# A change to a kernel

A Trainium2 kernel in raw Bass. Each change is traced through the code before it is run; then its result is given, and at the end why.

## The inputs

From the reference program:

~~~python
D_MODEL = 1024
BATCH = 1
SEQ = 1024
DEPTH = 1
D_MIX = D_MODEL
RET_WIDTH = D_MIX // 2
RET_HEADS = 4
RET_HEAD_DIM = RET_WIDTH // RET_HEADS
RET_CHUNK = 128
ROPE_BASE = 10000.0
SSM_WIDTH = D_MIX - RET_WIDTH
SSM_GROUP = 16
SSM_GROUPS = SSM_WIDTH // SSM_GROUP
SSM_STATE = 64
DT_MIN = 1e-3
DT_MAX = 1e-1
D_FF = 4 * D_MODEL
NORM_EPS = 1e-6
IN_COLS = 4 * RET_WIDTH + SSM_WIDTH
_first_inputs = first_inputs
CTX_LEN = 256
GRID_W = 64
D_SSM = D_MODEL
SSM_HEADDIM = 64
SSM_HEADS = D_SSM // SSM_HEADDIM
SSM_GROUPS_2 = 2
D_STATE = 128
D_CONV = 5
CHUNK = 128
D_POOL = D_MODEL
POOL_WINDOWS = (2, 4, 8, 16)
POOL_GROUP = D_POOL // len(POOL_WINDOWS)
D_MIX_2 = D_SSM + D_POOL
D_XBC = D_SSM + 2 * SSM_GROUPS_2 * D_STATE
D_IN_PROJ = D_SSM + D_XBC + 2 * SSM_HEADS + D_POOL
D_FF_2 = 4 * D_MODEL
EPS = 1e-6
IN_SPLITS = (D_SSM, D_SSM + D_XBC, D_SSM + D_XBC + 2 * SSM_HEADS)
_first_inputs_2 = second_inputs
_narrow_inputs = second_inputs
_drawn_inputs = setup_inputs
def setup_inputs(seed=0):
    out = dict(first_inputs(seed))
    for name, value in second_inputs(seed + 1).items():
        if name != "x":
            out[name + "_2"] = value
    return out
def setup_inputs(seed=0):
    import zlib
    import numpy as np
    out = dict(_drawn_inputs(seed))
    spreads = {}
    factors = {}
    for name, (base, spread) in spreads.items():
        noise = np.random.default_rng([zlib.crc32(name.encode()), seed]).standard_normal(out[name].shape)
        drawn = base * np.exp(spread * noise) if base else spread * noise
        out[name] = __import__('jax').numpy.asarray(drawn.astype(out[name].dtype))
    for name, factor in factors.items():
        out[name] = (out[name] * factor).astype(out[name].dtype)
    return out
~~~

## The kernel

This version passes the check below. Parts that the changes do not touch are left out, as marked.

~~~python
import math
from contextlib import ExitStack
import numpy as np
import concourse.bass as bass
from concourse import mybir
from concourse.alu_op_type import AluOpType as ALU
F32 = mybir.dt.float32
F32R = mybir.dt.float32r
I32 = mybir.dt.int32
ACT = mybir.ActivationFunctionType
P = 128
D_MODEL = 1024
SEQ = 1024
KT = D_MODEL // P
NC = SEQ // P
# ... lines 16 to 27 left out
GPT = GROUPS // FT
GT = GPT // 2
D_FF = 4096
HID = 4
# ... lines 32 to 34 left out
CTX = 256
CC = CTX // P
TOK2 = CTX + SEQ
SSM_HEADS = 16
HDIM = 64
NGRP = 2
HPG = SSM_HEADS // NGRP
XBC_TILES = 12
TAPS = 5
GRID_W = 64
# ... lines 45 to 51 stand in the diff
PI2_B = float((np.float32(TWO_PI - 6.28125).view(np.uint32) & np.uint32(0xFFFFF000)).view(np.float32))
PI2_C = TWO_PI - PI2_A - PI2_B
PI_LOW = 3.1415925
VEC = {}
_at = 0
for _name, _n in (("mix_pre", KT), ("mix_post", KT), ("mlp_pre", KT), ("mlp_post", KT), ("gn", HEADS),
# ... lines 58 to 77 left out
MLP_TILES = (MLP_STEPS + 2) * STEP_TILES
ADA_TILES = 48
XBC_END = P1_TILES + P2_TILES + MLP_TILES + XBC_TILES
UZ_END = XBC_END + 2 * KT
# ... lines 82 to 86 left out
    def link(self, ins):
        self.n += 1
        ins.then_inc(self.sem, 1)
        self.eng.wait_ge(self.sem, self.base + self.n)
# ... lines 91 to 99 left out
def bc(ap, dim, n):
    ap = ap.unsqueeze(dim)
    shape = list(ap.shape)
    shape[dim] = n
    return ap.broadcast_to(shape)
class Kit:
    pass
def placed(nc, ctx, k, names=""):
    at = [k.low_at]
    def sb(name, shape, dt=F32, high=False):
        size = -(-4 * math.prod(shape[1:]) // LINE) * LINE
        if high or at[0] + size > k.low_at + LOW_BYTES:
            sb.at = nc.sbuf_base
            return ctx.enter_context(nc.sbuf_tensor(name + names, shape, dt))
        sb.at, at[0] = at[0], at[0] + size
        return nc.alloc_sbuf_tensor_at(name + names, shape, dt, offset=sb.at)
    return sb
def open_kit(nc, ctx, d):
    k = Kit()
    def sb(name, shape, dt=F32):
        return ctx.enter_context(nc.sbuf_tensor(name, shape, dt))
    def sem(name):
        return ctx.enter_context(nc.semaphore(name))
    k.wstream = d.wstream
    k.ps = ctx.enter_context(nc.psum_tensor("ps", [P, 8, HALF], F32))
# ... lines 125 to 138 left out
    k.a_at = nc.sbuf_base
    assert k.a_at % LINE == 0
    k.a_hi, k.a_lo = sb("a_hi", [P, KT, SEQ], F32R), sb("a_lo", [P, KT, SEQ], F32R)
    k.w_loaded = [sem("w_loaded0"), sem("w_loaded1")]
    k.w_high, k.w_split, k.tile_done, k.zeroed = sem("w_high"), sem("w_split"), sem("tile_done"), sem("zeroed")
    k.pair_free = [sem("pair_free0"), sem("pair_free1")]
# ... lines 145 to 157 left out
def stream_split(pool, k, first, last):
    for n in range(first, last):
        s = n % 2
        pool.wait_ge(k.w_loaded[s], (n // 2 + 1) * 16)
        if n >= 2:
            pool.wait_ge(k.tile_done, n - 1)
        pool.tensor_copy(k.w_hi[:, s, :], k.w_raw[:, s, :]).then_inc(k.w_high, 1)
        pool.wait_ge(k.w_high, n + 1)
        pool.tensor_tensor(k.w_lo[:, s, :], k.w_raw[:, s, :], k.w_hi[:, s, :].bitcast(F32),
                           ALU.subtract).then_inc(k.w_split, 1)
# ... lines 168 to 173 left out
        ins = pe.matmul(o, w_lo, a_hi[:, c], start=False, stop=last)
    return ins
def tile_products(pe, k, s, hi, lo, outs, kts=KT, at=0, kt0=0, opens=True, closes=True):
    for kt in range(kts):
        c = slice(at + kt * P, at + (kt + 1) * P)
        ins = products(pe, k.w_hi[:, s, c], k.w_lo[:, s, c], hi[:, kt0 + kt, :], lo[:, kt0 + kt, :], outs,
                       opens and kt == 0, closes and kt == kts - 1)
    return ins
def both_halves(k, s):
    return [(k.ps[:, 2 * s + h, :], slice(h * HALF, (h + 1) * HALF)) for h in range(2)]
def gemm(pe, k, n, s, uses, hi, lo, outs=None):
    pe.wait_ge(k.w_split, n + 1)
    pe.wait_ge(k.pair_free[s], uses)
    tile_products(pe, k, s, hi, lo, outs or both_halves(k, s)).then_inc(k.tile_done, 1)
def phase1(nc, k, d):
    with ExitStack() as ctx:
        sb = placed(nc, ctx, k)
        def sem(name):
            return ctx.enter_context(nc.semaphore(name))
# ... lines 193 to 239 left out
        X = [k.ps[:, 4:6, :], k.ps[:, 6:8, :]]
        Xf = [x.rearrange("p a b -> p (a b)") for x in X]
        pair = [k.ps[:, 2 * s:2 * s + 2, :].rearrange("p a b -> p (a b)") for s in range(2)]
# ... lines 243 to 249 left out
        def _(sp):
# ... lines 251 to 275 left out
        def _(pool):
# ... lines 277 to 282 left out
        def _(pe):
            pe.wait_ge(k.w_split, 1)
            pe.wait_ge(ones_set, 2)
            for kt in range(KT):
                pe.wait_ge(h_split, kt + 1)
                ins = tile_products(pe, k, 0, h_hi, h_lo, both_halves(k, 0), kts=1, at=kt * P, kt0=kt,
                                    opens=kt == 0, closes=kt == KT - 1)
# ... lines 290 to 316 left out
            def tile_half(i, t, part):
# ... lines 318 to 321 left out
                ins = tile_products(pe, k, s, h_hi, h_lo, both_halves(k, s), kts=KT // 2, at=part * (KT // 2) * P,
                                    kt0=part * (KT // 2), opens=part == 0, closes=part == 1)
# ... lines 324 to 383 left out
            def step(i):
# ... lines 385 to 442 left out
                y_out = [X[region(i, SSM_Y)][:, g % 2, (g // 2) * P:(g // 2 + 1) * P] for g in range(GPT)]
# ... lines 444 to 465 left out
        def _(act):
# ... lines 467 to 606 left out
        def _(dve):
# ... lines 608 to 872 left out
    w.a_hi, w.a_lo = k.a_hi, k.a_lo
    w.g = sb("g", [P, 2 * HID, SEQ], F32R, high=True)
    w.gf = nc.alloc_sbuf_tensor_at(f"gf_{name}", [P, 2 * HID, SEQ], F32, offset=sb.at)
# ... lines 876 to 879 left out
    w.tmp = sb("tmp", [P, 2, SEQ], high=True)
    w.acc = sb("acc", [P, SEQ], high=True)
    w.col, w.rcol = sb("col", [P, 2 * NC]), sb("rcol", [P, 2 * NC])
    return w
def signals(nc, ctx, stage, names):
    return {n: ctx.enter_context(nc.semaphore(f"{stage}_{n}")) for n in names.split()}
# ... lines 886 to 888 left out
def half_of(h):
    return slice(h * HALF, (h + 1) * HALF)
# ... lines 891 to 893 left out
    def __init__(self, nc, ctx, name, k, w, gain, following=None, loads=False):
# ... lines 895 to 898 left out
        self.sq, self.added, self.sums, self.root, self.inv, self.row = (
            s[n] for n in ("sq", "added", "sums", "root", "inv", "row"))
# ... lines 901 to 1021 left out
def one_block(nc, *parts):
    with nc.Block() as block:
        @block.sync
        def _(sp):
# ... lines 1026 to 1028 left out
        def _(pool):
# ... lines 1030 to 1032 left out
        def _(pe):
# ... lines 1034 to 1036 left out
        def _(act):
# ... lines 1038 to 1040 left out
        def _(dve):
            for part in parts:
                part.vector(dve)
def output_halves_pe(pe, k, turn, n0, parts, ready=None):
    def half_tile(h, m, part):
        n, q = n0 + h * KT + m, m % 2
        hi, lo, kt0 = parts[part]
# ... lines 1048 to 1050 left out
        ins = tile_products(pe, k, q, hi, lo, [(k.ps[:, 2 * q + h, :], half_of(h))], kts=KT // 2, at=part * (KT // 2) * P,
                            kt0=kt0, opens=part == 0, closes=part == 1)
# ... lines 1053 to 1135 left out
def phase2(nc, ctx, k, d, w, turn):
# ... lines 1137 to 1140 left out
    X, Xf = aux(k)
    pair = [k.ps[:, 2 * q:2 * q + 2, :].rearrange("p a b -> p (a b)") for q in range(2)]
    g_hi, g_lo = k.a_hi[:, HEADS:KT, :], k.a_lo[:, HEADS:KT, :]
    raw, sq, gate, yc = k.norm_parts
# ... lines 1145 to 1221 left out
        tt = dve.tensor_tensor
# ... lines 1223 to 1252 left out
def modulations(dve, k, ch, later):
    a, _ = VEC["b_ada"]
# ... lines 1255 to 1260 left out
        ch.link(dve.scalar_tensor_tensor(out=k.mod[:, m, :], in0=k.md[:, first:first + KT, who], scalar=1.0,
                                         in1=k.vecs[:, slice(*VEC[norm])], op0=ALU.add, op1=ALU.mult))
# ... lines 1263 to 1266 left out
def mlp_phase(nc, ctx, k, d, w, base, name, before, turn, ada=False, out=None, ahead=False):
# ... lines 1268 to 1276 left out
    X, Xf = aux(k)
    pair = [k.ps[:, 2 * q:2 * q + 2, :].rearrange("p a b -> p (a b)") for q in range(2)]
# ... lines 1279 to 1310 left out
    def tensor(pe):
# ... lines 1312 to 1337 left out
        def half_step(first, h, other):
            n0, g0 = tile_base(first, h), hidden_uses(first, h)
            cols = half_of(h)
            for t in range(HID):
# ... lines 1342 to 1345 left out
                for kt in range(KT):
                    if first and t == 0:
                        pe.wait_ge(before.lo, h * KT + kt + 1)
                    ins = tile_products(pe, k, q, w.a_hi, w.a_lo, outs, kts=1, at=kt * P, kt0=kt, opens=kt == 0,
                                        closes=kt == KT - 1)
# ... lines 1351 to 1390 left out
        def first_half_ahead(n, q):
            pe.wait_ge(k.w_split, n + 1)
            pe.wait_ge(k.pair_free[q], n // 2)
            for kt in range(KT):
                pe.wait_ge(turn.lo, kt + 1)
                tile_products(pe, k, q, w.a_hi, w.a_lo, [(k.ps[:, 3 * q, :], half_of(0))], kts=1, at=kt * P, kt0=kt,
                              opens=kt == 0, closes=kt == KT - 1)
# ... lines 1398 to 1407 left out
    def scalar(act):
# ... lines 1409 to 1415 left out
        def columns_summed(i):
            act.wait_ge(ada_done, i)
            sums = X[1][:, 0, 0:3 * P].rearrange("p (m t c) -> p t m c", m=3, t=HID)
# ... lines 1419 to 1522 left out
    def vector(dve):
        ch = Chain(dve, s["chain"])
        tt = dve.tensor_tensor
        def half_step(first, h, other, own):
# ... lines 1527 to 1529 left out
            def square(t):
                dve.wait_ge(k.pair_free[t % 2], (n0 + t) // 2 + 1)
                tmp = w.tmp[:, t % 2, cols]
# ... lines 1533 to 1593 left out
        def weighted(i, t, who, at, first_sum):
            done = at * KT if at < HID else HID * KT + (at - HID) * 2 * KT
            dve.wait_ge(ada_in[at % 2], i * (ROUND_TILES // 2 * 16) + (at // 2 + 1) * 16)
            for kt in range(KT):
                for c in range(who):
                    sums, weights = ada_sum[:, t, first_sum + c, :], ada_w[at % 2][:, kt * P:(kt + 1) * P]
# ... lines 1600 to 1639 left out
ALL_C = NC + CC
# ... lines 1641 to 1656 left out
    v.a_hi, v.a_lo = k.a_hi, k.a_lo
    v.tok = sb("tok", [P, ALL_C, (XBC_TILES - 2) * P])
    v.bc = sb("bcT", [P, 4, TOK2])
    v.l_rows, v.x_rows = sb("l_rows", [P, SEQ], F32R), sb("x_rows", [P, SEQ])
# ... lines 1661 to 1663 left out
    v.e_tot, v.w_st = sb("e_tot", [P, ALL_C, 32]), sb("w_st", [P, ALL_C, 32])
    v.rows = sb("head_rows", [P, 80])
    v.own = sb("own_weight", [P, NC, SSM_HEADS])
    return v
def phase4(nc, k, d, v):
    with ExitStack() as ctx:
        def sb(n, shape, dt=F32):
            return ctx.enter_context(nc.sbuf_tensor(n, shape, dt))
# ... lines 1672 to 1675 left out
        sums = sb("sums4", [P, NC, 2, 2, 2, SSM_HEADS], F32R)
# ... lines 1677 to 1690 left out
        acc = raw[:, 0:CTX]
# ... lines 1692 to 1702 left out
        def _(sp):
# ... lines 1704 to 1709 left out
        def _(pool):
            stream_split(pool, k, B0 + 2, XBC_END + 2)
        @block.tensor
        def _(pe):
# ... lines 1714 to 1809 left out
        def _(act):
# ... lines 1811 to 1893 left out
        def _(dve):
# ... lines 1895 to 1922 left out
            def steps():
# ... lines 1924 to 1945 left out
                tt(dta[:, :, :], dt[:, :, :], bc(v.rows[:, 32:64], 1, ALL_C), ALU.mult).then_inc(s["chain"], 1)
# ... lines 1947 to 1949 left out
            def convolve(i, q, tap, bias, evacuated, cols=CONV_COLS):
                out = cv[:, q, 0:cols]
                dve.wait_ge(s["raw_ready"], i + 1)
                dve.wait_ge(k.pair_free[q], evacuated)
# ... lines 1954 to 1974 left out
            stt(out=v.w_st[:, :, :], in0=k.ps[:, 7, 0:320].rearrange("p (c h) -> p c h", h=32), scalar=1.0 * D_MODEL,
                in1=v.acs[:, :, :], op0=ALU.mult, op1=ALU.subtract).then_inc(s["dt_done"], 1)
            first_tiles(2)
            dve.wait_ge(s["evac_ready"], 2)
            tt(v.w_st[:, :, :], v.w_st[:, :, :], dt[:, :, :], ALU.mult).then_inc(s["e_ready"], 1)
# ... lines 1980 to 1982 left out
            for g in range(NGRP):
                for c0, c1, home in own_bc[g]:
                    tt(home, v.bc[:, g, c0 * P:c1 * P], v.bc[:, NGRP + g, c0 * P:c1 * P], ALU.mult).then_inc(s["own_in"], 1)
# ... lines 1986 to 2008 left out
            for g in range(NGRP):
                hs = slice(g * HPG, (g + 1) * HPG)
                rear = slice(SSM_HEADS + g * HPG, SSM_HEADS + (g + 1) * HPG)
                ch.link(tt(v.own[:, :, hs], dt[:, 0:NC, rear], bc(own_sums[:, g * NC:(g + 1) * NC], 2, HPG), ALU.mult))
            ch.link(stt(out=v.own[:, :, :], in0=v.own[:, :, :], scalar=1.0 * D_MODEL,
                        in1=bc(v.rows[:, 64:64 + SSM_HEADS], 1, NC), op0=ALU.mult, op1=ALU.add))
            dve.wait_ge(s["sums_rows"], 1)
            kind = [v.consts[:, SC_T + m:SC_T + m + 1] for m in range(3)]
            ts(v.x_rows[:, :], regions[1][:, 0:SEQ], kind[0], kind[1], ALU.mult, ALU.add).then_inc(s["chain"], 1)
            ts(v.l_rows[:, :], regions[1][:, 0:SEQ], kind[2], kind[0], ALU.mult, ALU.add).then_inc(s["chain"], 1)
            ch.n += 2
            dve.wait_ge(s["chain"], ch.base + ch.n)
def phase5(nc, k, d, v):
# ... lines 2022 to 2029 stand in the diff
        spare = v.tok[:, NC:ALL_C, :].rearrange("p a b -> p (a b)")
        state_f = v.bc[:, :, SEQ:TOK2]
        u_pad = big[:, 0:2, :].rearrange("p a (r c) -> p (a r) c", c=GRID_W)
        u_mid = u_pad[:, EDGE:EDGE + ROWS, :]
        back_tmp = big[:, 2, :]
        area = big[:, 3, :].rearrange("p (r c) -> p r c", r=ROWS)
        sums_r = spare[:, 0:(ROWS + 2 * EDGE) * GRID_W].rearrange("p (r c) -> p r c", c=GRID_W)
        sums_c = spare[:, 0:ROWS * (GRID_W + 2 * EDGE)].rearrange("p (r c) -> p r c", r=ROWS)
# ... lines 2038 to 2053 stand in the diff
        BWD_JOBS = 2
# ... lines 2055 to 2060 stand in the diff
        def values(c):
            return heads(v.tok[:, c, VAL:VAL + D_MODEL])
        def per_head(buf, c, r, n=HDIM):
            return bc(buf[:, c, SSM_HEADS * r:SSM_HEADS * (r + 1)], 2, n)
        @block.sync
        def _(sp):
# ... lines 2067 to 2084 stand in the diff
        def _(pe):
            def add_state(out, c, weighed=xw):
                for g in range(NGRP):
                    ins = pe.matmul(out[:, g, :], v.tok[:, c, g * P:(g + 1) * P], weighed[:, g * HALF:(g + 1) * HALF],
                                    start=True, stop=True)
                ins.then_inc(s["x_done"], 1)
            def ctx_states(first, cs):
                for m, c in enumerate(cs):
                    pe.wait_ge(s["xw_ready"], first + m + 1)
                    pe.wait_ge(x_free[m], first // 2)
                    add_state(X[m], c, ctx_values[first + m])
            def off(q, c):
                for g in range(NGRP):
                    ins = pe.matmul(X[q][:, g, :], v.bc[:, NGRP + g, c * P:(c + 1) * P], state[:, g * HALF:(g + 1) * HALF],
                                    start=True, stop=True)
                ins.then_inc(s["x_done"], 1)
            ctx_states(0, (NC, NC + 1))
            ctx_states(CC, (ALL_C - 1, ALL_C - 2))
            for i in range(NC):
                c = NC - 1 - i
                pe.wait_ge(x_free[0], back // 2 + i)
                pe.wait_ge(x_free[1], back // 2 + i)
# ... lines 2107 to 2134 stand in the diff
                pe.wait_ge(s["w_ready"], NGRP * i + g + 1)
                for h in range(g * HPG, (g + 1) * HPG):
                    cols = slice(h % HPG * P, (h % HPG + 1) * P)
                    ins = pe.matmul(Xf[(i + 1) % 2][:, h * HDIM:(h + 1) * HDIM], big[:, i % 2 * NGRP + g, cols],
                                    v.tok[:, i, VAL + h * HDIM:VAL + (h + 1) * HDIM], start=False, stop=True,
                                    skip_group_check=True)
                return ins
            def forward(i):
                y_at, st_at = (i + 1) % 2, i % 2
                pe.wait_ge(s["state_ready"], i + 1)
                for g in range(NGRP):
                    ins = pe.matmul(X[y_at][:, g, :], v.bc[:, NGRP + g, here(i)], state[:, half_of(g)], start=True, stop=True)
# ... lines 2147 to 2169 stand in the diff
            for i in range(NC):
# ... lines 2171 to 2177 stand in the diff
        @block.scalar
        def _(act):
            def load_area(g):
                act.dma_start(big[:, 3, :], d.pool_area[g, :, :]).then_inc(s["area_in"], 16)
# ... lines 2182 to 2254 stand in the diff
        def _(dve):
            ch = Chain(dve, s["chain"])
            tt = dve.tensor_tensor
            def weigh(c, r, out=xw[:, :]):
                tt(heads(out), values(c), per_head(v.w_st, c, r), ALU.mult).then_inc(s["xw_ready"], 1)
            def sum_state(c, r, q):
                ch.link(tt(heads(state[:, :]), heads(state[:, :]), per_head(v.e_tot, c, r), ALU.mult))
                tt(state[:, :], state[:, :], Xf[q], ALU.add).then_inc(x_free[q], 1)
            def from_ctx(r, cs, jobs):
                for m, c in enumerate(cs):
                    dve.wait_ge(s["x_done"], jobs + m + 1)
                    if m == 0:
                        dve.tensor_copy(state[:, :], Xf[0]).then_inc(x_free[0], 1)
                        dve.wait_ge(x_free[0], (jobs + 2) // 2)
                    else:
                        sum_state(c, r, m)
                        dve.wait_ge(x_free[m], (jobs + 2) // 2)
            def pool_tile(i):
# ... lines 2273 to 2279 stand in the diff
                    while span < width:
                        size = n + width - 2 * span
                        dst = sums if 2 * span < width else last
                        start = at if dst is not last or last is sums else EDGE
                        ch.link(tt(part(dst, start, size), part(src, at, size), part(src, at + span, size), ALU.add))
                        src, span = sums, 2 * span
                doubling(u_pad, sums_r, lambda b, a, n: b[:, a:a + n, :] if b is not c_pad else pooled, ROWS, c_pad)
                doubling(c_pad, sums_c, lambda b, a, n: b[:, :, a:a + n], GRID_W, sums_c)
                dve.wait_ge(s["area_in"], 16 * (i // 2 + 1))
                ch.link(tt(pooled, sums_c[:, :, at:at + GRID_W], area, ALU.mult))
                tt(pooled, pooled, u_mid, ALU.subtract).then_inc(s["pooled"], 1)
            fore, rear = (NC, NC + 1), (ALL_C - 1, ALL_C - 2)
            for m, (c, r) in enumerate([(c, 0) for c in fore] + [(c, 1) for c in rear]):
                if m == 3:
                    dve.wait_ge(s["x_done"], 1)
# ... lines 2295 to 2299 left out
            for i in range(NC):
                c = NC - 1 - i
                dve.wait_ge(s["y_back"], 16 * i)
                ch.link(tt(heads(y_even[:, :]), values(c), bc(v.own[:, c, :], 2, HDIM), ALU.mult))
                dve.wait_ge(s["x_done"], back + BWD_JOBS * i + 1)
                tt(heads(back_tmp), heads(Xf[0]), per_head(v.e_acs, c, 1), ALU.mult).then_inc(x_free[0], 1)
                dve.wait_ge(x_free[0], back // 2 + i + 1)
                tt(y_even[:, :], y_even[:, :], back_tmp, ALU.add).then_inc(s["y_ready"], 1)
                dve.wait_ge(s["x_done"], back + BWD_JOBS * i + 2)
                sum_state(c, 1, 1)
                if c:
                    weigh(c - 1, 1)
                pool_tile(i)
            dve.wait_ge(s["pooled"], KT)
# ... lines 2314 to 2352 stand in the diff
    pair = [k.ps[:, 2 * q:2 * q + 2, :].rearrange("p a b -> p (a b)") for q in range(2)]
    x_free = [s["x_free0"], s["x_free1"]]
    ident = k.mats[:, IDENT, :]
    PG = KT // NGRP
# ... lines 2357 to 2364 stand in the diff
    accs = [w.acc[:, :], w.mix[:, PG - 1, :]]
    yz = w.gf[:, :, :]
    vec = lambda name, t: k.vecs[:, VEC[name][0] + t:VEC[name][0] + t + 1]
    def pool_products_done(eng, t):
        p, e = t // FIRST, t % FIRST
        if e < FIRST - 1:
            if t >= DONE:
                eng.wait_ge(s["pool_out"], p * (FIRST - 1) + e + 1 - DONE)
        else:
            eng.wait_ge(k.tile_done, POOL0 + p + 1)
    def sync(sp):
        for j, t in enumerate(LATE):
            sp.dma_start(late_buf[j], d.u_scr[t, :, :]).then_inc(d_in[j], 16)
        sp.dma_start(w.x[:, :, :], d.y_tok.rearrange("c p n -> p c n")).then_inc(s["y_in"], 16)
        sp.dma_start(w.mix[:, :, :], d.z_scr.rearrange("t p n -> p t n")).then_inc(s["z_in"], 16)
        stream_load(sp, k, UZ_END + 4, OUT2_END + 4)
    def gpsimd(pool):
        stream_split(pool, k, UZ_END + 2, OUT2_END + 2)
    def tensor(pe):
        for t in range(DONE, KT):
            p, e = t // FIRST, t % FIRST
            if e == 0:
# ... lines 2387 to 2393 stand in the diff
            ins.then_inc(s["pool_out"] if e < FIRST - 1 else k.tile_done, 1)
        def value_transposes():
            pe.wait_ge(s["y_in"], 16)
            for t in range(KT):
                if t >= 2:
                    pe.wait_ge(x_free[t % 2], t // 2)
                else:
                    pe.wait_ge(s["plo"], KT - 1 + t)
                for c in range(NC):
                    ins = pe.transpose(Xf[t % 2][:, c * P:(c + 1) * P], w.x[:, c, t * P:(t + 1) * P], ident)
                ins.then_inc(s["x_done"], 1)
        def square_sums(g):
            pe.wait_ge(s["added"], PG * (g + 1))
# ... lines 2407 to 2409 left out
            ins.then_inc(s["sums"], 1)
# ... lines 2411 to 2417 left out
        for m in range(KT):
            n, q = PM0 + m, m % 2
            pe.wait_ge(k.w_split, n + 1)
            pe.wait_ge(k.pair_free[q], n // 2)
            if m == 0:
                pe.wait_ge(s["plo"], FIRST + 1)
            tile_products(pe, k, q, w.a_hi, w.a_lo, both_halves(k, q), kts=KT // 2, closes=False)
            if m == 0:
                value_transposes()
                pe.wait_ge(s["plo"], KT)
# ... lines 2428 to 2430 left out
            tile_products(pe, k, q, w.a_hi, w.a_lo, both_halves(k, q), kts=KT // 2, at=KT // 2 * P, kt0=KT // 2,
                          opens=False).then_inc(k.tile_done, 1)
# ... lines 2433 to 2437 left out
    def scalar(act):
        def pooled_high(t):
            pool_products_done(act, t // 2 * 2 + 1)
            act.activation(w.a_hi[:, t, :], flat[t % FIRST], ACT.Copy, scale=vec("pool_scale", t)).then_inc(s["pmhi"], 1)
        for t in range(DONE):
            pooled_high(t)
        for j, t in enumerate(LATE):
            act.wait_ge(d_in[j], 16)
            act.activation(w.a_hi[:, t, :], late_buf[j], ACT.Copy).then_inc(s["dhi"], 1)
        for t in range(DONE, KT):
            pooled_high(t)
        act.wait_ge(s["dlo"], len(LATE))
        for t in range(KT):
            act.wait_ge(x_free[t % 2], t // 2 + 1)
            if t >= 2:
                act.wait_ge(s["added"], t - 1)
            act.activation(w.tmp[:, t % 2, :], yz[:, t, :], ACT.Square).then_inc(s["sq"], 1)
        def pooled_part(m):
            q = m % 2
            act.wait_ge(k.tile_done, PM0 + m + 1)
            if m == PG - 1:
                act.wait_ge(s["sums"], NGRP)
            act.activation(w.mix[:, m, :], pair[q], ACT.Copy).then_inc(k.pair_free[q], 1)
        def root(g):
            act.wait_ge(s["sums"], g + 1)
            act.activation(w.col[:, g * NC:(g + 1) * NC], Xf[g][:, 0:NC], ACT.Sqrt, bias=k.eps[:, :], scale=1.0 * NGRP)\
               .then_inc(s["root"], 1)
        def high(t):
            act.wait_ge(s["raw"], t + 1)
            act.activation(w.xr[:, t, :], w.tmp[:, t % 2, :], ACT.Copy).then_inc(s["hi"], 1)
# ... lines 2468 to 2481 left out
        def load_x(h):
            act.dma_start(w.x[:, :, half_of(h)], d.x2_scr[:, :, half_of(h)]).then_inc(turn.x_loaded, 16)
        output_halves_act(act, turn, take, load_x)
    def vector(dve):
        tt, stt = dve.tensor_tensor, dve.scalar_tensor_tensor
# ... lines 2487 to 2500 left out
        def add(t):
            acc = accs[t // PG]
            dve.wait_ge(s["sq"], t + 1)
            if t % PG == 0:
                dve.tensor_copy(acc, w.tmp[:, t % 2, :]).then_inc(s["added"], 1)
# ... lines 2506 to 2519 left out
        def low(t):
            dve.wait_ge(s["hi"], t + 1)
            tt(w.g[:, t, :], w.tmp[:, t % 2, :], w.xr[:, t, :].bitcast(F32), ALU.subtract).then_inc(s["lo"], 1)
# ... lines 2523 to 2531 left out
        def take(m, h):
            q, cols = m % 2, half_of(h)
            dve.wait_ge(k.tile_done, Y0 + h * KT + m + 1)
# ... lines 2535 to 2540 left out
def clear_semaphores(nc):
    with nc.Block() as block:
        @block.gpsimd
        def _(pool):
# ... lines 2545 to 2560 left out
    d.u_scr, d.z_scr = scratch("u_rows", [KT, P, SEQ]), scratch("z_rows", [KT, P, SEQ])
# ... lines 2562 to 2587 left out
def tile_of(w, m, rows=slice(None)):
    w = w[rows, m * P:(m + 1) * P]
    return w.reshape(-1, P, P).transpose(1, 0, 2).reshape(P, -1)
def weight_stream(a):
    w_in, glu, w_out = a["w_in"][0], a["w_glu"][0], a["w_out"][0]
    w_in2, w_out2, pool_w = a["w_in_2"][0], a["w_out_2"][0], a["pool_w_2"][0]
# ... lines 2594 to 2598 left out
    out += [tile_of(w_out, m) for m in range(KT)] * 2
    def mlp(w1, w2):
        for b in (0, *range(MLP_STEPS), MLP_STEPS - 1):
            for m in range(HID):
                yield tile_of(w1, b * HID + m)
            rows = slice(b * HID * P, (b + 1) * HID * P)
            for m in range(KT // 2):
                yield np.concatenate([tile_of(w2, 2 * m, rows), tile_of(w2, 2 * m + 1, rows)], axis=1)
    out += mlp(a["w_ff1"][0], a["w_ff2"][0])
# ... lines 2608 to 2614 stand in the diff
    out += [tile_of(w_out2, m, slice(0, 1024)) for m in range(KT)] * 2
    out += mlp(a["w_mlp1_2"][0], a["w_mlp2_2"][0])
    assert len(out) == ALL_TILES
    return np.ascontiguousarray(np.stack(out))
def columns(v):
    return np.asarray(v).reshape(-1, P).T
# ... lines 2621 to 2710 left out
~~~

## The check

Each version is built for the chip and then run in the instruction-level simulator with its race detector on. The run must end, and the outputs must be finite and agree with the reference within bounds. A version can fail by a data race, a semaphore race, a deadlock, NaN or inf, wrong values, a read of memory that it has not written, or a refusal by the build. The simulator fills memory that was never written with NaN and refuses most reads of bytes that still belong to an earlier tile.

## Change 1, to the kernel above

~~~diff
--- before.py
+++ after.py
@@ -45,7 +45,10 @@
 ROWS = SEQ // GRID_W
 WINDOWS = (2, 4, 8, 16)
 EDGE = max(WINDOWS) // 2
-SPLIT_EARLY = 5
+SPLIT_EARLY = 4
+BACK_Z = 5
+QUAD = 4
+FILL = (4, 4, 4, 3, 3, 3, 3, 0)
 TWO_PI = 2.0 * math.pi
 ROUND = 12582912.0
 PI2_A = 6.28125
@@ -2022,8 +2025,6 @@
     with ExitStack() as ctx:
         def sb(n, shape, dt=F32):
             return ctx.enter_context(nc.sbuf_tensor(n, shape, dt))
-        def over(n, tile):
-            return nc.alloc_sbuf_tensor_at(n, [P, SEQ], F32, offset=k.a_at + tile * SEQ * 4)
         state, y_even, xw = (sb(n, [P, SEQ]) for n in ("state5", "y5", "xw5"))
         big = sb("big5", [P, 4, SEQ])
         pad = sb("pad5", [P, ROWS * (GRID_W + 2 * EDGE)])
@@ -2038,16 +2039,18 @@
         c_pad = pad[:, :].rearrange("p (r c) -> p r c", r=ROWS)
         pooled = c_pad[:, :, EDGE:EDGE + GRID_W]
         cb = pad[:, SEQ:SEQ + NGRP * P].rearrange("p (g t) -> p g t", g=NGRP)
-        y_odd = over("y_odd5", KT - 3)[:, :]
+        y_odd = pad[:, 0:SEQ]
         moving = sb("moving5", [P, SSM_HEADS, P], F32R)
         y_of = [y_even[:, :], y_odd]
         ctx_values = [xw, y_even, big[:, 2, :], xw]
         stage = k.ada_w
         s = signals(nc, ctx, "p5", "chain xw_ready moving_ready d_done chosen e_ready w_ready cb_done cb_ready off_done fore_ready "
-                                   "st_done state_ready diag_done y_ready y_back y_out0 y_out1 z_out d_out "
-                                   "d_in dhi dlo x_done x_free0 x_free1 cleared area_in pooled")
+                                   "st_done state_ready diag_done y_ready y_back y_out0 y_out1 u_in0 u_in1 u_in2 u_in3 z_out d_out "
+                                   "dhi dlo x_done x_free0 x_free1 cleared area_in pooled")
         x_free = [s["x_free0"], s["x_free1"]]
-        y_out = [s["y_out0"], s["y_out1"]]
+        y_out, u_in = [s["y_out0"], s["y_out1"]], [s[f"u_in{t}"] for t in range(SPLIT_EARLY)]
+        QUADS = SSM_HEADS // QUAD
+        direction = [k.ps[:, r, :].rearrange("p (h t) -> p h t", t=P) for r in range(2)]
         X, Xf = aux(k)
         pair = [k.ps[:, 2 * q:2 * q + 2, :].rearrange("p a b -> p (a b)") for q in range(2)]
         VAL = NGRP * P
@@ -2055,6 +2058,12 @@
         after = v.consts[:, SC_FORE:SC_FORE + P].bitcast(I32)
         back = 2 * CC
         fwd = back + BWD_JOBS * NC
+        def u_tile(i):
+            return XBC_END + (2 * i if i < BACK_Z else BACK_Z + i)
+        def z_tile(i):
+            return XBC_END + (2 * i + 1 if i < BACK_Z else KT + i)
+        Z0 = z_tile(BACK_Z)
+        raw_u = [xw[:, :], big[:, 0, :], big[:, 1, :], stage[:, :]]
         block = ctx.enter_context(nc.Block())
         def heads(ap):
             return ap.rearrange("p (h n) -> p h n", h=SSM_HEADS)
@@ -2067,18 +2076,24 @@
             stream_load(sp, k, XBC_END + 4, UZ_END + 4)
             sp.wait_ge(s["z_out"], 16 * KT)
             sp.wait_ge(s["d_out"], 16 * KT)
-            for i in range(SPLIT_EARLY):
-                sp.wait_ge(s["dlo"], i)
-                sp.dma_start(stage[:, :], d.u_scr[i, :, :]).then_inc(s["d_in"], 16)
+            sp.wait_ge(s["st_done"], NC - 1)
+            sp.wait_ge(s["diag_done"], NC - 1)
+            sp.wait_ge(s["z_out"], 16 * KT)
+            for t in range(SPLIT_EARLY):
+                sp.dma_start(raw_u[t], d.u_scr[t, :, :]).then_inc(u_in[t], 16)
         @block.gpsimd
         def _(pool):
             pool.memset(big[:, 0:2, :], 0.0).then_inc(s["cleared"], 1)
             pool.memset(pad[:, :], 0.0).then_inc(s["cleared"], 1)
-            stream_split(pool, k, XBC_END + 2, UZ_END + 2)
+            stream_split(pool, k, XBC_END + 2, UZ_END - 1)
             pool.wait_ge(s["y_back"], 16 * NC)
+            at = UZ_END - 1
             for i in range(NC):
                 pool.wait_ge(s["y_ready"], NC + i + 1)
                 pool.dma_start(d.y_tok[i, :, :], y_of[i % 2], accum_op=ALU.add).then_inc(y_out[i % 2], 16)
+                if at < UZ_END + 2 and sum(FILL[:i + 2]) >= KT * (at - 1 - Z0):
+                    stream_split(pool, k, at, at + 1)
+                    at += 1
             for q in range(2):
                 pool.wait_ge(y_out[q], 16 * NC // 2)
         @block.tensor
@@ -2107,28 +2122,40 @@
                 off(0, c)
                 pe.wait_ge(s["xw_ready"], back + i + 1)
                 add_state(X[1], c)
-                for q in range(0 if i else 1, 2):
-                    n = XBC_END + 2 * i + q
-                    gemm(pe, k, n, q, n // 2, v.a_hi, v.a_lo)
+                for n in ([u_tile(i)] if i else []) + ([z_tile(i)] if i < BACK_Z else []):
+                    gemm(pe, k, n, n % 2, n // 2, v.a_hi, v.a_lo)
             def here(i):
                 return slice(i * P, (i + 1) * P)
-            def exponents(i, g):
-                pe.wait_ge(s["moving_ready"], i + 1)
-                if i or g:
-                    pe.wait_ge(s["e_ready"], NGRP * i + g)
-                if i and g == 0:
+            def exponents(i, j):
+                pe.wait_ge(s["moving_ready"], QUADS * i + j + 1)
+                if i or j:
+                    pe.wait_ge(s["e_ready"], QUADS * i + j)
+                if i and j == 0:
                     pe.wait_ge(s["cb_ready"], i)
-                for b in range(2):
-                    at = g * HPG + b * HPG // 2
-                    for r in range(2):
-                        rows = slice(r * P // 2, (r + 1) * P // 2)
-                        ins = pe.matmul(k.ps[:, 2 * r + b, :].rearrange("p (h t) -> p h t", t=P), v.l_rows[rows, here(i)],
-                                        moving[rows, at:at + HPG // 2, :], start=True, stop=True)
+                for r in range(2):
+                    rows = slice(r * P // 2, (r + 1) * P // 2)
+                    ins = pe.matmul(direction[r], v.l_rows[rows, here(i)], moving[rows, j * QUAD:(j + 1) * QUAD, :],
+                                    start=True, stop=True)
                 ins.then_inc(s["d_done"], 1)
+            def z_steps(count):
+                for _ in range(count):
+                    n, kt = Z0 + z_steps.at // KT, z_steps.at % KT
+                    if kt == 0:
+                        pe.wait_ge(k.w_split, n + 1)
+                        if n == Z0:
+                            pe.wait_ge(k.pair_free[1], u_tile(KT - 2) // 2 + 1)
+                        else:
+                            pe.wait_ge(k.pair_free[(n - 1) % 2], (n - 1) // 2 + 1)
+                    ins = tile_products(pe, k, n % 2, v.a_hi, v.a_lo, both_halves(k, 1), kts=1, at=kt * P, kt0=kt,
+                                        opens=kt == 0, closes=kt == KT - 1)
+                    if kt == KT - 1:
+                        ins.then_inc(k.tile_done, 1)
+                    z_steps.at += 1
+            z_steps.at = 0
             def products_cb(i):
-                pe.wait_ge(s["chosen"], NGRP * (i + 1))
+                pe.wait_ge(s["chosen"], QUADS * (i + 1))
                 for g in range(NGRP):
-                    ins = pe.matmul(k.ps[:, 2, g * P:(g + 1) * P], v.bc[:, g, here(i)], v.bc[:, NGRP + g, here(i)],
+                    ins = pe.matmul(k.ps[:, 1, g * P:(g + 1) * P], v.bc[:, g, here(i)], v.bc[:, NGRP + g, here(i)],
                                     start=True, stop=True)
                 ins.then_inc(s["cb_done"], 1)
             def own_chunk(i, g):
@@ -2147,23 +2174,30 @@
                 ins.then_inc(s["off_done"], 1)
                 if i + 1 < NC:
                     exponents(i + 1, 0)
-                pe.wait_ge(s["xw_ready"], back + NC + i + 1)
-                if i:
-                    pe.wait_ge(s["y_ready"], NC + i)
-                for g in range(NGRP):
-                    ins = pe.matmul(X[st_at][:, g, :], v.tok[:, i, g * P:(g + 1) * P], xw[:, half_of(g)], start=True, stop=True)
-                ins.then_inc(s["st_done"], 1)
+                z_steps(FILL[i] > 0)
                 if i + 1 < NC:
+                    pe.wait_ge(s["xw_ready"], back + NC + i + 1)
+                    if i:
+                        pe.wait_ge(s["y_ready"], NC + i)
+                    for g in range(NGRP):
+                        ins = pe.matmul(X[st_at][:, g, :], v.tok[:, i, g * P:(g + 1) * P], xw[:, half_of(g)],
+                                        start=True, stop=True)
+                    ins.then_inc(s["st_done"], 1)
                     exponents(i + 1, 1)
+                z_steps(FILL[i] > 1)
                 pe.wait_ge(s["fore_ready"], i + 1)
                 own_chunk(i, 0)
                 if i + 1 < NC:
+                    exponents(i + 1, 2)
+                z_steps(FILL[i] > 3)
+                own_chunk(i, 1).then_inc(s["diag_done"], 1)
+                if i + 1 < NC:
+                    exponents(i + 1, 3)
+                    z_steps(FILL[i] > 2)
                     products_cb(i + 1)
-                own_chunk(i, 1).then_inc(s["diag_done"], 1)
-            for q in range(2):
-                pe.wait_ge(k.pair_free[q], UZ_END // 2)
-            for g in range(NGRP):
-                exponents(0, g)
+            pe.wait_ge(k.pair_free[0], u_tile(KT - 1) // 2 + 1)
+            for j in range(QUADS):
+                exponents(0, j)
             products_cb(0)
             for q in range(2):
                 pe.wait_ge(x_free[q], fwd // 2)
@@ -2171,7 +2205,8 @@
                 forward(i)
             pe.wait_ge(k.w_split, UZ_END + 1)
             pe.wait_ge(s["dlo"], 2)
-            pe.wait_ge(s["e_ready"], NGRP * NC)
+            for q in range(2):
+                pe.wait_ge(k.pair_free[q], UZ_END // 2)
             for e in range(2):
                 tile_products(pe, k, UZ_END % 2, v.a_hi, v.a_lo, [(k.ps[:, 2 * e + h, :], half_of(h)) for h in range(2)],
                               kts=2, at=e * 2 * P)
@@ -2182,73 +2217,86 @@
             def rows_out(i, t):
                 act.wait_ge(s["pooled"], i + 1)
                 act.dma_start(d.u_scr[t, :, :].rearrange("p (r c) -> p r c", r=ROWS), pooled).then_inc(s["d_out"], 16)
-            def make_moving(i):
+            def make_moving(i, j):
                 if i:
-                    act.wait_ge(s["d_done"], NGRP * i)
-                for h in range(SSM_HEADS):
+                    act.wait_ge(s["d_done"], QUADS * (i - 1) + j + 1)
+                for h in range(j * QUAD, (j + 1) * QUAD):
                     ins = act.activation(moving[:, h, :], v.x_rows[:, i * P:(i + 1) * P], ACT.Copy,
                                          scale=v.consts[:, SC_HEAD + h:SC_HEAD + h + 1])
                 ins.then_inc(s["moving_ready"], 1)
+            def z_out(i, q):
+                n = z_tile(i)
+                act.wait_ge(k.tile_done, n + 1)
+                act.wait_ge(s["z_out"], 16 * i)
+                act.activation(stage[:, :], pair[q], ACT.Silu).then_inc(k.pair_free[n % 2], 1)
+                act.wait_ge(k.pair_free[n % 2], n // 2 + 1)
+                act.dma_start(d.z_scr[i, :, :], stage[:, :]).then_inc(s["z_out"], 16)
             load_area(KT // 2 - 1)
             act.wait_ge(s["cleared"], 2)
             for i in range(NC):
                 c, t = NC - 1 - i, KT - 1 - i
-                n = XBC_END + 2 * i
                 act.wait_ge(s["y_ready"], i + 1)
                 act.dma_start(d.y_tok[c, :, :], y_even[:, :]).then_inc(s["y_back"], 16)
+                n = u_tile(i)
                 act.wait_ge(k.tile_done, n + 1)
                 act.wait_ge(s["pooled"], i)
-                act.activation(u_mid, pair[0].rearrange("p (r c) -> p r c", r=ROWS), ACT.Copy).then_inc(k.pair_free[0], 1)
-                if i == NC - 1:
-                    rows_out(i, t)
-                act.wait_ge(k.tile_done, n + 2)
-                act.wait_ge(s["z_out"], 16 * i)
-                act.activation(stage[:, :], pair[1], ACT.Silu).then_inc(k.pair_free[1], 1)
-                act.wait_ge(k.pair_free[1], n // 2 + 1)
-                act.dma_start(d.z_scr[i, :, :], stage[:, :]).then_inc(s["z_out"], 16)
-                if i < NC - 1:
-                    rows_out(i, t)
+                act.activation(u_mid, pair[n % 2].rearrange("p (r c) -> p r c", r=ROWS), ACT.Copy)\
+                   .then_inc(k.pair_free[n % 2], 1)
+                if i < BACK_Z:
+                    z_out(i, 1)
+                rows_out(i, t)
                 if t % 2 == 0 and t:
                     load_area(t // 2 - 1)
                 if i == 0:
-                    make_moving(0)
-            def exps(i):
-                if i >= 2:
+                    for j in range(QUADS):
+                        make_moving(0, j)
+            def exp(i, j):
+                if j:
+                    pass
+                elif i >= 2:
                     act.wait_ge(s["diag_done"], i - 1)
                 else:
                     act.wait_ge(s["pooled"], KT)
-                for g in range(NGRP):
-                    act.wait_ge(s["chosen"], NGRP * i + g + 1)
-                    act.activation(big[:, i % 2 * NGRP + g, :], pair[0], ACT.Exp).then_inc(s["e_ready"], 1)
+                act.wait_ge(s["chosen"], QUADS * i + j + 1)
+                act.activation(big[:, i % 2 * NGRP + j // 2, half_of(j % 2)], k.ps[:, 0, :], ACT.Exp).then_inc(s["e_ready"], 1)
             def copy_cb(i):
                 act.wait_ge(s["cb_done"], i + 1)
                 if i:
                     act.wait_ge(s["w_ready"], 2 * i)
                 else:
                     act.wait_ge(s["d_out"], 16 * KT)
-                act.activation(pad[:, SEQ:SEQ + NGRP * P], k.ps[:, 2, 0:NGRP * P], ACT.Copy).then_inc(s["cb_ready"], 1)
+                act.activation(pad[:, SEQ:SEQ + NGRP * P], k.ps[:, 1, 0:NGRP * P], ACT.Copy).then_inc(s["cb_ready"], 1)
             def copy_out(i):
                 act.wait_ge(s["diag_done"], i + 1)
                 if i >= 2:
                     act.wait_ge(y_out[i % 2], 16 * (i // 2))
                 elif i:
-                    act.wait_ge(k.tile_done, UZ_END)
+                    act.wait_ge(s["d_out"], 16 * KT)
                 else:
                     act.wait_ge(s["y_back"], 16 * NC)
                 act.activation(y_of[i % 2], Xf[(i + 1) % 2], ACT.Copy).then_inc(s["y_ready"], 1)
-            exps(0)
+            for j in range(QUADS):
+                exp(0, j)
+                make_moving(1, j)
             copy_cb(0)
-            make_moving(1)
-            for i in range(NC):
-                if i + 1 < NC:
-                    exps(i + 1)
-                    copy_cb(i + 1)
+            evacuated = BACK_Z
+            for i in range(NC - 1):
+                for j in range(QUADS):
+                    exp(i + 1, j)
+                    if j + 1 < QUADS and i + 2 < NC:
+                        make_moving(i + 2, j)
+                copy_cb(i + 1)
                 copy_out(i)
+                if sum(FILL[:i + 1]) >= KT * (evacuated + 1 - BACK_Z):
+                    z_out(evacuated, 1)
+                    evacuated += 1
                 if i + 2 < NC:
-                    make_moving(i + 2)
-                if i < SPLIT_EARLY:
-                    act.wait_ge(s["d_in"], 16 * (i + 1))
-                    act.activation(v.a_hi[:, i, :], stage[:, :], ACT.Copy).then_inc(s["dhi"], 1)
+                    make_moving(i + 2, QUADS - 1)
+            act.wait_ge(k.tile_done, UZ_END)
+            for t in range(SPLIT_EARLY):
+                act.wait_ge(u_in[t], 16)
+                act.activation(v.a_hi[:, t, :], raw_u[t], ACT.Copy).then_inc(s["dhi"], 1)
+            copy_out(NC - 1)
             act.wait_ge(s["d_out"], 16 * KT)
             act.wait_ge(s["z_out"], 16 * KT)
         @block.vector
@@ -2273,7 +2321,7 @@
                 t = KT - 1 - i
                 width = WINDOWS[t // 2]
                 at = EDGE - width // 2
-                dve.wait_ge(k.pair_free[0], XBC_END // 2 + i + 1)
+                dve.wait_ge(k.pair_free[u_tile(i) % 2], u_tile(i) // 2 + 1)
                 dve.wait_ge(s["d_out"], 16 * i)
                 def doubling(src, sums, part, n, last):
                     span = 1
@@ -2314,39 +2362,38 @@
             dve.wait_ge(x_free[1], fwd // 2)
             dve.tensor_copy(state[:, :].rearrange("p (a n) -> p a n", a=4), state_f).then_inc(s["state_ready"], 1)
             weigh(0, 0)
-            def choose(i, g):
-                dve.wait_ge(s["d_done"], NGRP * i + g + 1)
-                fore, rear = (p.rearrange("p (h t) -> p h t", h=HPG) for p in pair)
-                dve.copy_predicated(fore, bc(after, 1, HPG), rear).then_inc(s["chosen"], 1)
-            def low_part(i):
-                if i < SPLIT_EARLY:
-                    dve.wait_ge(s["dhi"], i + 1)
-                    tt(v.a_lo[:, i, :], stage[:, :], v.a_hi[:, i, :].bitcast(F32), ALU.subtract).then_inc(s["dlo"], 1)
-            for g in range(NGRP):
-                choose(0, g)
+            def choose(i, j):
+                dve.wait_ge(s["d_done"], QUADS * i + j + 1)
+                dve.copy_predicated(direction[0], bc(after, 1, QUAD), direction[1]).then_inc(s["chosen"], 1)
+            def weigh_decays(i, g):
+                dve.wait_ge(s["cb_ready"], i + 1)
+                dve.wait_ge(s["e_ready"], QUADS * i + 2 * (g + 1))
+                decays = big[:, i % 2 * NGRP + g, :].rearrange("p (h t) -> p h t", h=HPG)
+                tt(decays, decays, bc(cb[:, g, :], 1, HPG), ALU.mult).then_inc(s["w_ready"], 1)
+            for j in range(QUADS):
+                choose(0, j)
             for i in range(NC):
-                dve.wait_ge(s["cb_ready"], i + 1)
-                for g in range(NGRP):
-                    dve.wait_ge(s["e_ready"], NGRP * i + g + 1)
-                    decays = big[:, i % 2 * NGRP + g, :].rearrange("p (h t) -> p h t", h=HPG)
-                    tt(decays, decays, bc(cb[:, g, :], 1, HPG), ALU.mult).then_inc(s["w_ready"], 1)
-                if i:
-                    low_part(i - 1)
+                weigh_decays(i, 0)
                 dve.wait_ge(s["off_done"], i + 1)
                 y = heads(Xf[(i + 1) % 2])
                 tt(y, y, per_head(v.e_acs, i, 0), ALU.mult).then_inc(s["fore_ready"], 1)
                 if i + 1 < NC:
                     choose(i + 1, 0)
-                dve.wait_ge(s["state_ready"], i + 1)
-                ch.link(tt(heads(state[:, :]), heads(state[:, :]), per_head(v.e_tot, i, 0), ALU.mult))
+                weigh_decays(i, 1)
                 if i + 1 < NC:
+                    dve.wait_ge(s["state_ready"], i + 1)
+                    ch.link(tt(heads(state[:, :]), heads(state[:, :]), per_head(v.e_tot, i, 0), ALU.mult))
+                    dve.wait_ge(s["st_done"], i + 1)
+                    tt(state[:, :], state[:, :], Xf[i % 2], ALU.add).then_inc(s["state_ready"], 1)
                     choose(i + 1, 1)
-                dve.wait_ge(s["st_done"], i + 1)
-                tt(state[:, :], state[:, :], Xf[i % 2], ALU.add).then_inc(s["state_ready"], 1)
-                if i + 1 < NC:
                     weigh(i + 1, 0)
+                    choose(i + 1, 2)
+                    choose(i + 1, 3)
+            for t in range(SPLIT_EARLY):
+                dve.wait_ge(s["dhi"], t + 1)
+                tt(v.a_lo[:, t, :], raw_u[t], v.a_hi[:, t, :].bitcast(F32), ALU.subtract).then_inc(s["dlo"], 1)
 def phase6(nc, ctx, k, d, w, turn):
-    s = signals(nc, ctx, "p6", "d_in0 d_in1 d_in2 dhi dlo y_in z_in pool_out pmhi plo x_done x_free0 x_free1 sq added sums "
+    s = signals(nc, ctx, "p6", "d_in0 d_in1 d_in2 d_in3 dhi dlo y_in z_in pool_out pmhi plo x_done x_free0 x_free1 sq added sums "
                                "root inv row raw hi lo")
     part = Engines()
     X, Xf = aux(k)
@@ -2357,8 +2404,8 @@
     FIRST = KT // 2
     POOL0, PM0, Y0 = UZ_END, UZ_END + 2, UZ_END + 2 + KT
     LATE = range(SPLIT_EARLY, KT)
-    late_buf = [w.tmp[:, 0, :], w.tmp[:, 1, :], w.acc[:, :]]
-    d_in = [s["d_in0"], s["d_in1"], s["d_in2"]]
+    late_buf = [w.tmp[:, 0, :], w.tmp[:, 1, :], w.acc[:, :], w.gf[:, 0, :]]
+    d_in = [s[f"d_in{j}"] for j in range(KT - SPLIT_EARLY)]
     outs = [k.ps[:, 0:2, :], k.ps[:, 2:4, :], X[0], X[1]]
     DONE = 2
     flat = [o.rearrange("p a b -> p (a b)") for o in outs]
@@ -2387,7 +2434,7 @@
                 pe.wait_ge(k.w_split, POOL0 + p + 1)
             if t >= FIRST:
                 pe.wait_ge(s["plo"], t - FIRST + 1)
-            if t + 1 >= SPLIT_EARLY:
+            if t >= SPLIT_EARLY:
                 pe.wait_ge(s["dlo"], t // 2 * 2 + 2 - SPLIT_EARLY)
             ins = tile_products(pe, k, p, w.a_hi, w.a_lo, [(outs[e][:, h, :], half_of(h)) for h in range(2)],
                                 kts=2, at=e * 2 * P, kt0=t // 2 * 2)
@@ -2608,7 +2655,8 @@
     out += [tile_of(w_in2, m) for m in (16, 17, 18, 19, 8, 9, 10, 11, 12, 13, 14, 15)]
     u2 = w_in2[:, 2592:3616]
     for m in range(KT):
-        out += [tile_of(u2, KT - 1 - m), tile_of(w_in2, m)]
+        out += [tile_of(u2, KT - 1 - m)] + [tile_of(w_in2, m)] * (m < BACK_Z)
+    out += [tile_of(w_in2, m) for m in range(BACK_Z, KT)]
     pool = [[tile_of(pool_w[g], m) for m in range(2)] for g in range(4)]
     out += [np.concatenate(pool[0] + pool[1], axis=1), np.concatenate(pool[2] + pool[3], axis=1)]
     out += [tile_of(w_out2, m, slice(1024, 2048)) for m in range(KT)]
~~~

### Trace

1. The diff, in order.
- Constants: `SPLIT_EARLY` 5 to 4, `BACK_Z = 5`, `QUAD = 4`, `FILL = (4, 4, 4, 3, 3, 3, 3, 0)`.
- `over` goes; `y_odd` becomes `pad[:, 0:SEQ]`; semaphores `u_in0..3` replace `d_in`; `direction` is PSUM banks 0 and 1.
- `u_tile`, `z_tile`, `Z0` and `raw_u` are new.
- SP: four u loads into `xw`, `big` 0 and 1, and `stage`.
- Pool: the last three splits move into the `y_tok` loop.
- PE: exponents by quads of four heads, z products in single `kt` steps on banks 2 and 3, C·B in bank 1, state product only for i < 7.
- ACT: `make_moving`, `exp`, `z_out`, and evacuation gated by `FILL`.
- DVE: `choose` by quads, `weigh_decays`, low parts at the end.
- Phase 6: `d_in3`, a fourth late buffer in `w.gf`. Host: stream order.

2. Tile order. Let E be `XBC_END`; E is even, since the old loop used `n = XBC_END + 2 * i + q` with slot q. `u_tile` gives E+0, 2, 4, 6, 8, then 10, 11, 12. `z_tile` gives E+1, 3, 5, 7, 9, then 13, 14, 15. The host emits u, z alternately for m < 5, then u for m = 5, 6, 7, then z 5 to 7: the same sixteen positions. `Z0` = E+13 and `UZ_END` = E+16. These agree.

3. Backward uses of the pairs. Does `gemm(pe, k, n, n % 2, n // 2, ...)` find its pair released? Tile E+11 waits for `pair_free[1]` >= E/2+5, met by the evacuation of E+9. Tile E+12 waits for `pair_free[0]` >= E/2+6, met by E+10. `pool_tile` waits on the matching parity and count. After the loop `pair_free[0]` is E/2+7 and `pair_free[1]` is E/2+6.

4. `y_odd` in `pad`. The pad has 16·80 = 1280 columns; `y_odd` takes 0 to 1023 and `cb` 1024 to 1279. The pooled rows also live there, but `copy_out(1)` waits for `d_out` 16·KT, so every DMA reading them has landed; `copy_cb(0)` waits for the same count. No overlap remains.

5. Banks 0 and 1. `exponents(i, j)` waits for `e_ready` `QUADS * i + j`, so the previous quad was chosen and read by `Exp` before banks 0 and 1 are rewritten. `products_cb` writes bank 1 after `chosen` 4(i+1), and the next chunk's first exponents wait for `cb_ready`. The Trainium skill's PSUM page raises an error for two engines on one bank and quadrant at once; these waits keep them apart.

6. First forward trips. PE in `forward(0)`: `exponents(1, 0)` needs `moving_ready` 5, supplied by `make_moving(1, 0)` before the ACT loop; `e_ready` 4 and `cb_ready` 1 come from `exp(0, ...)` and `copy_cb(0)`. `exponents(1, 1)` needs `e_ready` 5, from `exp(1, 0)` after `choose(1, 0)`, which DVE issues after `fore_ready`. `own_chunk(0, 1)` needs `w_ready` 2 from `weigh_decays(0, 1)`. The trip completes.

7. Pool's late splits. With `at` = E+15 the test at i = 0 is 8 >= 8, so Pool waits for `tile_done` E+14, that is tile E+13, finished in `forward(1)`. The y DMA of chunk 0 was issued before, and `forward(1)` needs only `y_ready` NC+1, so it proceeds. E+16 is tried at i = 3 (18 >= 16), E+17 at i = 5 (24 >= 24). Nothing circular appears on Pool's side alone.

8. z steps by hand. Each `forward(i)` with i < 7 calls `z_steps` with `FILL[i] > 0`, `> 1`, `> 3`, `> 2`. Steps: forward 0 runs 0–3, forward 1 runs 4–7, forward 2 runs 8–11, forward 3 runs 12–14, forward 4 runs 15–17. Step 7 ends tile E+13, step 15 ends tile E+14, step 16 opens tile E+15.

9. Opening E+14 at step 8. It waits for `pair_free[1]` >= (E+13)//2+1 = E/2+7, the release by `z_out(5)`. ACT runs it at its i = 1, after `copy_out(1)`, because 8 >= 8. `copy_out(1)` needs `diag_done` 2 from `forward(1)`, which PE has already issued when it reaches `forward(2)`. This boundary falls between two forwards and closes.

10. Opening E+15 at step 16. The wait is `pe.wait_ge(k.pair_free[(n - 1) % 2], (n - 1) // 2 + 1)`: `pair_free[0]` >= E/2+8. Step 3 left it at E/2+7, so only `z_out(6)`, with n = E+14, can supply the eighth increment. When does ACT run that? At its i = 3 the test is `sum(FILL[:4])` = 15 >= 16, false. At i = 4 it is 18 >= 16, true, but only after the four `exp(5, j)`, `copy_cb(5)` and `copy_out(4)`.

11. What those need from PE. `forward(4)` is ordered: `exponents(5, 0)`, step 15, state product, `exponents(5, 1)`, step 16, `own_chunk(4, 0)`, `exponents(5, 2)`, `own_chunk(4, 1)` with the fifth `diag_done`. ACT's `exp(5, 2)` waits for `chosen` 23, hence for `d_done` from `exponents(5, 2)`, which sits behind step 16. `copy_out(4)` also needs `diag_done` 5, behind it too. PE therefore waits for ACT and ACT for PE. Could another increment release `pair_free[0]`? In the printed phase only u evacuations and `z_out` touch it, and the later wait for `UZ_END // 2` = E/2+8 leaves no surplus.

12. Remaining places. The SP u loads wait for `z_out` 16·KT, which follows `z_out(7)` and lies beyond the stall. Phase 6's fourth `late_buf` has its own `d_in3`, loaded by SP and waited by ACT at 16. `t >= SPLIT_EARLY` asks `dlo` for 2 at t = 4, 5 and 4 at t = 6, 7, matching four late tiles.

13. Weighing. Steps 4 to 6 show no race or unwritten read earlier in the run, and steps 8 to 11 give a cycle that holds on every schedule: PE at `pair_free[0]` >= E/2+8 in `forward(4)`, ACT in `exp(5, 2)`, with DVE and Pool stopping behind them. The forecast is that the run never ends.

Verdict before the run: it deadlocks (chance of passing: 3 in 100).

### Result

The version deadlocked.

~~~text
DeadlockException: Deadlock detected!
simulate(): machine quiescent with 25 timeline(s) still parked — deadlock:
  core 0 I-10099: parked on SemWait { wait: SyncWait { sync_type: semaphore, id: 135, ant_name: Some("p5_y_ready"), wait_mode: sem_ge_imm, wait_value: Some(13), wait_reg: None }, receive_overhead_ns: 8 }
  core 0 I-11109: parked on SemWait { wait: SyncWait { sync_type: semaphore, id: 106, ant_name: Some("pair_free0"), wait_mode: sem_ge_imm, wait_value: Some(74), wait_reg: None }, receive_overhead_ns: 29 }
  core 0 I-11626: parked on SemWait { wait: SyncWait { sync_type: semaphore, id: 145, ant_name: Some("p5_chosen"), wait_mode: sem_ge_imm, wait_value: Some(23), wait_reg: None }, receive_overhead_ns: 8 }
[cut]
~~~

## Trying a fix

Steps 10 and 11 found this cycle. PE's wait is `pair_free0` at 74, so E is 132; ACT's is `p5_chosen` at 23; Pool's is `p5_y_ready` at 13, for chunk 4. `FILL` must complete E+14 within `forward(3)`, as already holds for E+13 in `forward(1)`.

~~~diff
--- before.py
+++ after.py
@@ -49,5 +49,5 @@
 BACK_Z = 5
 QUAD = 4
-FILL = (4, 4, 4, 3, 3, 3, 3, 0)
+FILL = (4, 4, 4, 4, 3, 3, 2, 0)
 TWO_PI = 2.0 * math.pi
 ROUND = 12582912.0
~~~

The sums become 16 after `forward(3)` and 24 after `forward(6)`. ACT then runs `z_out(6)` at its i = 3, behind only the fourth `diag_done`, before PE needs it in `forward(4)`. Pool tries E+16 at i = 2, after issuing its y DMA, and step 15 needs nothing later from Pool. The last tile still ends before `forward(7)`. The main risk is a fault in the tail or phase 6 that the stall hid. Chance of passing: 86 in 100.

The patched version passed the check.

The run confirms that the phase ends and the check passes with the new `FILL`; the patched version was not run on a chip. The patch cures the fault: all 24 z steps still run inside the forward loop, and step 15, which ends tile E+14, moves from `forward(4)` to `forward(3)`. The forecast's "behind only the fourth `diag_done`" is false: before `z_out(6)` ACT also passes its `exp(4, j)`, `copy_cb(4)` and, in `copy_out(3)`, a wait for `y_out[1]` at 16. Its "must complete E+14 within `forward(3)`" is too strict: by the printed waits, step 15 could stay in `forward(4)` if step 16 came no earlier than `forward(5)` (not run).

## Why change 1 failed

The rule comes from the code: a release must not sit behind work that its waiter has yet to issue. Before the change no z product ran in the forward loop; each tile was a whole `gemm` in the backward loop, and its evacuation on ACT waited for nothing that PE issued later. A chip would hang too by these waits (not run); the Trainium skill's page "Debugging Trainium Hangs" names unsatisfiable waits as a cause of hangs.

The trace in hindsight. The verdict was right, and by the real cause. Steps 8, 10 and 11 decided it, and they hold: they place step 16 in `forward(4)` and its release behind `exp(5, 2)`. Step 7's reading of Pool also fits, since its park at 13 is NC + 4 + 1, chunk 4. The patched version, which differs only in `FILL`, supports the closings of steps 4, 5 and 12 in the simulator alone. Step 3's counts start from E/2 on each pair, which likely rests on the left-out earlier phases; the park at 74 agrees with them.

To carry over. When filler matmuls are spread over a loop by a count table, and a buffer's release on another engine is gated by the same table, check at each tile's opening that its wait does not stand before work that the releasing engine must still pass before the release. Ending each tile with the last step of a trip is one way to meet this in this loop.
